# Encoder layers with neighbourhood, dilated and memory attention and a convolutional feed-forward

A Trainium2 kernel in Tile, and a series of changes to it. Each change is traced through the code, then its result is given.

For each layer the kernel normalises `x`, projects it with `w_in`, runs three attention branches (`a_head_job`, `b_job`, `m_head_job`), gates and sums them, and closes each sublayer with `sublayer_end`; a convolutional gated feed-forward follows the attention. Operands are split into a high and a low F32R part, and `mm3` multiplies them with three matmuls into PSUM. `Woven` runs Python generators as jobs on a modelled clock: `wv.tick()` interleaves their code with the main stream, `need` and `give` order them by flags, and `pe` chains all PE instructions in code order. SBUF tiles come from tagged slots in pools (`m`, `h`, `ka`, `y`, `acc`, `sq`, `sq2` and others), and the dependencies between engines follow from the tracked accesses to each tile. `sublayer_end` sums squares of its output tiles into `acc`, and `end_job` uses that sum to normalise each half and add it to `x`.

## The inputs

The reference program's inputs, by name, type and shape:

~~~text
x: float32 [1, 512, 1024]
mem: float32 [1, 256, 1024]
mem_norm_g: float32 [1024]
g_pre_mix: float32 [2, 1024]
w_in: float32 [2, 1024, 5632]
rpb_na: float32 [2, 6, 15, 31]
w_mem_kv: float32 [2, 1024, 512]
b_gate: float32 [2, 3, 1024]
w_br_a: float32 [2, 384, 1024]
w_br_b: float32 [2, 128, 1024]
w_br_m: float32 [2, 256, 1024]
w_out: float32 [2, 1024, 1024]
g_post_mix: float32 [2, 1024]
g_pre_ffn: float32 [2, 1024]
w_up: float32 [2, 1024, 5632]
conv_w: float32 [2, 3, 5632]
conv_b: float32 [2, 5632]
w_down: float32 [2, 2816, 1024]
g_post_ffn: float32 [2, 1024]
~~~

## The kernel

This version passes the check below.

~~~python
import heapq
import concourse.bass as bass
import concourse.tile as tile
from concourse import mybir
from concourse._compat import with_exitstack
F32 = mybir.dt.float32
F32R = mybir.dt.float32r
AF = mybir.ActivationFunctionType
ALU = mybir.AluOpType
AX = mybir.AxisListType
D_MODEL = 1024
SEQ = 512
GRID_W = 64
N_MEM = 256
NA_HEADS = 6
MEM_HEADS = 4
D_FF = 2816
KD = D_MODEL // 128
NIN = 44
NFF = D_FF // 128
RMS_EPS = 1e-6
BIG = 1e30
HALVES = (slice(0, 256), slice(256, 512))
FULL = slice(0, 512)
FIRST = (0, 3, 6, 1, 4, 7)
ORDER = mybir.DependencyInfo(mybir.DependencyClass.NoSync, mybir.DependencyReason.DATA)
V_PRE, V_POST, V_PREF, V_POSTF, V_BG, V_CW, V_CB = 0, 8, 16, 24, 32, 56, 188
V_N = 232
LAT_QK, LAT_SM, LAT_T = 1.0, 4.5, 1.5
STEP_A, STEP_B, STEP_M = 9.0, 12.0, 8.0
class Woven:
    def __init__(self, tc):
        self.tc, self.nc = tc, tc.nc
        self.clk, self.seq = 0.0, 0
        self.jobs, self.waiting, self.flags = [], [], set()
        self.prev, self.busy = None, False
    def pe(self, inst, cost):
        ins = inst.ins
        if self.prev is not None:
            self.tc.add_manual_dep(ins, self.prev.name, ORDER, reason="issue order")
        self.prev = ins
        self.clk += cost
    def spawn(self, gen, delay=0.0):
        self.seq += 1
        heapq.heappush(self.jobs, (self.clk + delay, self.seq, gen))
    def _step(self):
        due, _, gen = heapq.heappop(self.jobs)
        self.clk = max(self.clk, due)
        self.busy = True
        got = next(gen, None)
        self.busy = False
        if got is None:
            return
        if isinstance(got, str):
            if got in self.flags:
                self.spawn(gen)
            else:
                self.waiting.append((got, gen))
        else:
            self.spawn(gen, got)
    def tick(self):
        while not self.busy and self.jobs and self.jobs[0][0] <= self.clk:
            self._step()
    def give(self, flag):
        self.flags.add(flag)
        for f, gen in [w for w in self.waiting if w[0] == flag]:
            self.spawn(gen)
        self.waiting = [w for w in self.waiting if w[0] != flag]
    def need(self, *flags):
        for f in flags:
            while f not in self.flags:
                self._step()
@with_exitstack
def tile_hybrid_encoder(ctx, tc, xT, memT, memg, vecs, rpb, w_in, w_kv, w_bra, w_brb, w_brm,
                        w_out, w_up, w_down, c_ident, c_mask, c_tab0, c_tab1, out):
    nc = tc.nc
    depth = w_in.shape[0]
    const = ctx.enter_context(tc.tile_pool(name="const", bufs=1))
    wp = ctx.enter_context(tc.tile_pool(name="wp", bufs=3))
    mp = ctx.enter_context(tc.tile_pool(name="mp", bufs=38))
    hp = ctx.enter_context(tc.tile_pool(name="hp", bufs=16))
    tp = ctx.enter_context(tc.tile_pool(name="tp", bufs=2))
    sp = ctx.enter_context(tc.tile_pool(name="sp", bufs=12))
    ps_mm = ctx.enter_context(tc.tile_pool(name="ps_mm", bufs=3, space=bass.MemoryType.PSUM))
    ps_s = ctx.enter_context(tc.tile_pool(name="ps_s", bufs=2, space=bass.MemoryType.PSUM))
    ps_t = ctx.enter_context(tc.tile_pool(name="ps_t", bufs=2, space=bass.MemoryType.PSUM))
    ps_o = ctx.enter_context(tc.tile_pool(name="ps_o", bufs=1, space=bass.MemoryType.PSUM))
    uid, last_copy, last_act = [0], [None], [None]
    wv = Woven(tc)
    def nm(s):
        uid[0] += 1
        return f"{s}_{uid[0]}"
    def big(dt=F32R, shape=(128, 512)):
        return mp.tile(list(shape), dt, tag="m", name=nm("m"))
    def htile(dt=F32R, shape=(128, 512)):
        return hp.tile(list(shape), dt, tag="h", name=nm("h"))
    def ktile(dt=F32R, shape=(128, 512)):
        return tp.tile(list(shape), dt, tag="ka", name=nm("ka"), bufs=6)
    def ytile(shape=(128, 512)):
        return tp.tile(list(shape), F32, tag="y", name=nm("y"), bufs=8)
    def small(tag, bufs, shape=(128, 256)):
        return tp.tile(list(shape), F32, tag=tag, name=nm(tag), bufs=bufs)
    def smalls(n=2):
        return sp.tile([128, n], F32, tag="st", name=nm("st"))
    def mmbank(shape=(128, 512)):
        return ps_mm.tile(list(shape), F32, tag="mm", name=nm("mm"))
    def sbank(shape=(128, 512)):
        return ps_s.tile(list(shape), F32, tag="s", name=nm("s"))
    def tbank(shape=(128, 512)):
        return ps_t.tile(list(shape), F32, tag="pt", name=nm("pt"))
    def obank(p=64):
        return ps_o.tile([p, 512], F32, tag="o", name=nm("o"))
    def f32(ap):
        return ap.bitcast(F32)
    xs = [const.tile([128, 4, 512], F32, name=f"x{i}") for i in range(2)]
    x = [xs[k // 4][:, k % 4, :] for k in range(KD)]
    def load_x(half):
        for i in range(2):
            nc.sync.dma_start(out=xs[i][:, :, half], in_=xT[:, 4 * i:4 * i + 4, half])
    load_x(HALVES[0])
    ident = const.tile([128, 128], F32, name="ident")
    nc.scalar.dma_start(out=ident, in_=c_ident)
    vec = const.tile([128, depth, V_N], F32, name="vec")
    nc.scalar.dma_start(out=vec, in_=vecs)
    mg = const.tile([128, KD], F32, name="mg")
    nc.scalar.dma_start(out=mg, in_=memg)
    mean = const.tile([128, 1], F32, name="mean")
    nc.gpsimd.memset(mean, 1.0 / D_MODEL)
    ones = const.tile([128, 128], F32, name="ones")
    nc.gpsimd.memset(ones, 1.0)
    eps = const.tile([128, 1], F32, name="eps")
    nc.gpsimd.memset(eps, RMS_EPS)
    zero = const.tile([128, 8], F32, name="zero")
    nc.gpsimd.memset(zero, 0.0)
    mask = const.tile([128, 3, 256], F32, name="mask")
    nc.gpsimd.dma_start(out=mask, in_=c_mask)
    tab0 = const.tile([128, 2, 515], F32, name="tab0")
    nc.gpsimd.dma_start(out=tab0, in_=c_tab0)
    tab1 = const.tile([128, 2, 256], F32, name="tab1")
    nc.gpsimd.dma_start(out=tab1, in_=c_tab1)
    def split(src, hi, lo, eng=None):
        last_copy[0] = nc.scalar.copy(hi, src).ins
        (eng or nc.vector).tensor_sub(lo, src, f32(hi))
    def weights(src, K, C, slot=None, eng=None):
        raw = wp.tile([128, K, C], F32, tag="wraw", name=nm("wraw"))
        nc.sync.dma_start(out=raw, in_=src)
        if slot is None:
            hi = wp.tile([128, K, C], F32R, tag="whi", name=nm("whi"), bufs=2)
            lo = wp.tile([128, K, C], F32R, tag="wlo", name=nm("wlo"), bufs=2)
            split(raw, hi, lo, eng)
            return [(hi[:, k, :], lo[:, k, :]) for k in range(K)]
        n = 512 // C
        w = []
        for k in range(0, K, n):
            c = min(n, K - k)
            hi, lo = slot(F32R, (128, c, C)), slot(F32R, (128, c, C))
            split(raw[:, k:k + c, :], hi, lo, eng)
            w += [(hi[:, i, :], lo[:, i, :]) for i in range(c)]
        return w
    def mm(ps, a, b, first, last, cost):
        wv.pe(nc.tensor.matmul(ps, a, b, start=first, stop=last), cost)
    def mm3(ps, a, b, first, last, n=512):
        (ah, al), (bh, bl) = a, b
        cost = max(n, 256) / 2400.0
        mm(ps, ah, bh, first, False, cost)
        mm(ps, ah, bl, False, False, cost)
        mm(ps, al, bh, False, last, cost)
    def transposes(ps, srcs):
        for i, s in enumerate(srcs):
            wv.pe(nc.tensor.transpose(ps[:, 128 * i:128 * i + 128], s, ident), 0.11)
    def linear(ps, w, rhs, cols=FULL, c0=0, k0=0, total=None):
        n = len(w)
        total = total or n
        for k in range(n):
            mm3(ps, [t[:, c0:c0 + 128] for t in w[k]], [t[:, cols] for t in rhs[k0 + k]],
                k0 + k == 0, k0 + k == total - 1, cols.stop - cols.start)
            wv.tick()
    def transpose_split(srcs, slot=big):
        ps = tbank()
        transposes(ps, srcs)
        hi, lo = slot(), slot()
        split(ps, hi, lo)
        return hi, lo
    def sumsq_add(acc, src, first, slot=None):
        if first:
            nc.scalar.activation(acc, src, AF.Square)
        else:
            n = acc.shape[-1]
            sq = slot((128, 256)) if slot else small("sq2", 4) if n == 256 else small("sq", 1, (128, 512))
            nc.scalar.activation(sq, src, AF.Square)
            nc.vector.tensor_add(acc, acc, sq)
    def acctile():
        return small("acc", 2, (128, 512))
    def rstd_job(acc, n, box):
        nb = n // 128
        bank = tbank((128, n + nb))
        pr, pt = bank[:, 0:n], bank[:, n:n + nb]
        for b in range(nb):
            mm(pt[:, b:b + 1], acc[:, 128 * b:128 * b + 128], mean, True, True, 0.11)
        rs = smalls(nb)
        nc.scalar.activation(rs, pt, AF.Sqrt, bias=eps, scale=1.0)
        nc.vector.reciprocal(rs, rs)
        diag = small("h32", 4, (128, n))
        for b in range(nb):
            nc.vector.tensor_scalar_mul(diag[:, 128 * b:128 * b + 128], ident, rs[:, b:b + 1])
        yield 1.2
        mm(pr, ones, diag, True, True, n * 4 / 2400.0)
        box.append(pr)
    def normed(src, g, rs, hi, lo):
        h32 = small("h32", 4)
        nc.vector.scalar_tensor_tensor(out=h32, in0=src, scalar=g, in1=rs, op0=ALU.mult, op1=ALU.mult)
        split(h32, hi, lo)
    def pre_norm_job(l, goff, acc, hs, i):
        half, box = HALVES[i], []
        yield from rstd_job(acc[:, half], 256, box)
        for k in range(KD):
            normed(x[k][:, half], vec[:, l, goff + k:goff + k + 1], box[0], hs[k][0][:, half], hs[k][1][:, half])
        yield 1.2
        wv.give(f"h{l}.{goff}.{i}")
    def post_norm_tile(l, goff, m, ps, og, acc, cols, first):
        nc.scalar.activation(og[m][:, cols], ps, AF.Copy, scale=vec[:, l, goff + m:goff + m + 1])
        sumsq_add(acc[:, cols], ps, first)
    def end_job(l, goff, og, acc, acc2, i, then):
        half, box = HALVES[i], []
        yield 1.4
        yield from rstd_job(acc[:, half], 256, box)
        for k in range(KD):
            nc.vector.tensor_mul(og[k][:, half], og[k][:, half], box[0])
            nc.vector.tensor_add(x[k][:, half], x[k][:, half], og[k][:, half])
            if acc2 is not None:
                sumsq_add(acc2[:, half], x[k][:, half], k == 0)
            else:
                nc.sync.dma_start(out=out[:, k, half], in_=x[k][:, half])
        if then is not None:
            yield 9.0
            yield from then(i)
    def h_tiles():
        return [(htile(), htile()) for _ in range(KD)]
    def mem_norm_job(l, hm, slot):
        raws = []
        for k2 in range(KD // 2):
            t = slot(F32, (128, 2, N_MEM))
            nc.scalar.dma_start(out=t, in_=memT[:, 2 * k2:2 * k2 + 2, :])
            raws += [t[:, 0, :], t[:, 1, :]]
        acc = small("h32", 4)
        for k in range(KD):
            sumsq_add(acc, raws[k], k == 0)
        yield 14.0
        box = []
        yield from rstd_job(acc, N_MEM, box)
        for k in range(KD):
            t = slot(F32R, (128, 2, N_MEM))
            normed(raws[k], mg[:, k:k + 1], box[0], t[:, 0, :], t[:, 1, :])
            hm.append((t[:, 0, :], t[:, 1, :]))
        yield 1.2
        wv.give(f"mem{l}")
    def mem_v_job(l, ps, vm):
        vT = small("h32", 4)
        nc.scalar.copy(vT, ps)
        yield 0.7
        pt = tbank((128, 2, 128))
        transposes(pt.rearrange("p a b -> p (a b)"), [vT[:, 128 * j:128 * j + 128] for j in range(2)])
        t = big(F32R, (128, 2, 2, 128))
        split(pt, t[:, 0], t[:, 1])
        vm.append(t)
        wv.give(f"vm{l}.{len(vm)}")
    def mem_kv(l, hm, km, vm):
        wv.need(f"mem{l}")
        for m in range(4):
            w = weights(w_kv[l, m], KD, 128)
            ps = mmbank((128, N_MEM))
            linear(ps, w, hm, slice(0, N_MEM))
            if m < 2:
                t = big(F32R, (128, 2, N_MEM))
                split(ps, t[:, 0, :], t[:, 1, :])
                km.append(t)
            else:
                wv.spawn(mem_v_job(l, ps, vm), 0.5)
    def group_weights(srcs, engs):
        return [weights(s, KD, 128, big, e) for s, e in zip(srcs, engs)]
    def group_banks():
        return [mmbank(), mmbank(), sbank(), sbank(), obank(128), tbank()]
    def run_group(grp, hs, half, flag):
        wv.need(flag)
        ws, pss = grp
        for i in range(0, len(ws), 2):
            for k in range(KD):
                rhs = [t[:, half] for t in hs[k]]
                for w, ps in zip(ws[i:i + 2], pss[i:i + 2]):
                    mm3(ps[:, half], w[k], rhs, k == 0, k == KD - 1, 256)
                wv.tick()
    def proj(l, m, hs):
        w = weights(w_in[l, m], KD, 128)
        ps = mmbank()
        linear(ps, w, hs)
        return ps
    def v_job(vT, vs, flag):
        yield 1.0
        vs.append(transpose_split([vT[:, 128 * j:128 * j + 128] for j in range(4)]))
        yield 1.5
        wv.give(flag)
    def softmax_rows(P, S, negmax):
        den = smalls(1)
        nc.scalar.activation(P, S, AF.Exp, bias=negmax, scale=-1.0, accum_out=den)
        nc.vector.reciprocal(den, den)
        nc.vector.tensor_scalar_mul(P, P, den)
    def a_block(ap):
        return ap.rearrange("p (i b c) -> p b i c", i=8, b=4)
    def a_q(ps, qkv):
        hi, lo = big(), big()
        v4 = lambda t: t.rearrange("p (b i c) -> p b i c", b=4, i=8)
        split(a_block(ps), v4(hi), v4(lo))
        qkv[0].append((hi, lo))
    def a_k(ps, qkv):
        kk = [ktile(F32R, (128, 528)) for _ in range(2)]
        for t in kk:
            nc.gpsimd.tensor_copy(t[:, 0:8], zero)
            nc.gpsimd.tensor_copy(t[:, 520:528], zero)
        nc.scalar.activation(kk[0][:, 8:520], ps, AF.Copy, scale=-0.125)
        nc.vector.scalar_tensor_tensor(out=kk[1][:, 8:520], in0=ps, scalar=-0.125, in1=f32(kk[0][:, 8:520]),
                                       op0=ALU.mult, op1=ALU.subtract)
        qkv[1].append(kk)
    def a_v(ps, qkv, flag):
        vT = small("sq", 1, (128, 512))
        ps3 = ps.rearrange("p (r c) -> p r c", r=8)
        vv = vT.rearrange("p (j r c) -> p j r c", j=4, r=8)
        nc.scalar.copy(vv[:, 1:4], ps3[:, :, 8:56].rearrange("p r (j c) -> p j r c", j=3))
        nc.vector.tensor_copy(vv[:, 0, :, 8:16], ps3[:, :, 0:8])
        nc.vector.tensor_copy(vv[:, 0, :, 0:8], ps3[:, :, 56:64])
        wv.spawn(v_job(vT, qkv[2], flag))
    def kwin(t, b):
        ap = t[:, 16 * b:16 * b + 480]
        return bass.AP(ap.tensor, ap.offset, [list(ap.ap[0]), [16, 2], [64, 8], [1, 16]])
    def a_bias(l, h):
        n01, n2r = ytile((128, 2, 256)), ytile((128, 2, 256))
        raw = n2r[:, 1, :]
        nc.gpsimd.dma_start(out=raw, in_=rpb[l, h])
        neg = (n01[:, 0, :], n01[:, 1, :], n01[:, 1, :], n2r[:, 0, :])
        for c, n in ((0, neg[0]), (1, neg[1]), (2, neg[3])):
            nc.gpsimd.tensor_sub(n, mask[:, c, :], raw)
        return neg
    def a_head_job(l, h, qkv, neg, oa):
        qs, ks, vs = qkv
        pr, row = h // 2, 64 * (h % 2)
        qh, ql = (t[row:row + 64, :] for t in qs[pr])
        kh, kl = (t[row:row + 64, :] for t in ks[pr])
        P = []
        for bp in range(2):
            s = sbank((128, 2, 256))
            for b2 in range(2):
                b = 2 * bp + b2
                qsl = slice(128 * b, 128 * b + 128)
                mm3(s[:, b2, :], (qh[:, qsl], ql[:, qsl]), (kwin(kh, b), kwin(kl, b)), True, True, 256)
            S = ytile((128, 2, 256))
            for b2 in range(2):
                b = 2 * bp + b2
                m = smalls(1)
                nc.vector.tensor_tensor_reduce(out=S[:, b2, :], in0=s[:, b2, :], in1=neg[b],
                                               op0=ALU.add, op1=ALU.min, accum_out=m, scale=1.0, scalar=3e38)
                softmax_rows(S[:, b2, :], S[:, b2, :], m)
                P.append(S[:, b2, :])
            yield LAT_QK if bp == 0 else LAT_SM
        vh, vl = vs[pr]
        c0, c1 = slice(0, 128), slice(128, 256)
        t0 = transpose_split([P[0][:, c0], P[3][:, c1], P[0][:, c1], P[1][:, c0]])
        yield 0.6
        t1 = transpose_split([P[1][:, c1], P[2][:, c0], P[2][:, c1], P[3][:, c0]])
        yield LAT_T
        po = obank()
        po2 = po.rearrange("p (b q) -> p b q", b=4)
        order = ((0, t0, 0, po2[:, 0:4:3, :]), (1, t0, 256, po[:, 0:256]),
                 (2, t1, 0, po[:, 128:384]), (3, t1, 256, po[:, 256:512]))
        order = (order[0], order[2], order[1], order[3])
        for j, t, off, dst in order:
            vsl = slice(128 * j + row, 128 * j + row + 64)
            rhs = [u[:, off:off + 256] for u in t]
            if j == 0:
                rhs = [u.rearrange("p (b q) -> p b q", b=2) for u in rhs]
            mm3(dst, (vh[:, vsl], vl[:, vsl]), rhs, j == 0, j == 3, 256)
        if h % 2 == 0:
            oa.append((big(), big()))
        dh, dl = oa[pr]
        src = po2.rearrange("p b (i c) -> p b i c", i=8)
        a, b_ = a_block(dh[row:row + 64, :]), a_block(dl[row:row + 64, :])
        nc.scalar.copy(a, src)
        nc.vector.tensor_sub(b_, src, f32(a))
        yield 1.5
        wv.give(f"oa{l}.{h}")
    def b_cls(ap):
        return ap.rearrange("p (j r) -> p r j", r=4)
    def r3(t):
        return t.rearrange("p (r j) -> p r j", r=4)
    def b_q(ps, qkv):
        hi, lo = big(), big()
        nc.scalar.activation(r3(hi), b_cls(ps), AF.Copy, scale=-0.125)
        nc.vector.scalar_tensor_tensor(out=r3(lo), in0=b_cls(ps), scalar=-0.125, in1=f32(r3(hi)),
                                       op0=ALU.mult, op1=ALU.subtract)
        qkv[0].append((hi, lo))
    def b_k(g, ps, qkv):
        hi, lo = big(), big()
        if g == 0:
            split(ps, hi, lo)
        else:
            split(b_cls(ps), r3(hi), r3(lo))
        qkv[1].append((hi, lo))
    def b_v(g, ps, qkv, flag):
        vT = small("sq", 1, (128, 512))
        if g == 0:
            nc.scalar.copy(vT, ps)
        else:
            nc.scalar.copy(r3(vT), b_cls(ps))
        wv.spawn(v_job(vT, qkv[2], flag))
    def b_job(l, sl, cp, qkv, po, ob):
        qs, ks, vs = qkv
        row = 64 * sl
        P, S1 = [], ytile((128, 2, 256))
        for c2 in range(2):
            r = 2 * cp + c2
            rsl = slice(128 * r, 128 * r + 128)
            S = ytile()
            s0 = sbank()
            mm3(s0, [t[row:row + 64, rsl] for t in qs[0]], [t[row:row + 64, :] for t in ks[0]], True, True)
            m0, m1 = smalls(1), smalls(1)
            nc.vector.tensor_tensor_reduce(out=S, in0=s0, in1=tab0[:, sl, 3 - r:515 - r],
                                           op0=ALU.add, op1=ALU.min, accum_out=m0, scale=1.0, scalar=3e38)
            s1 = sbank((128, 2, 128))
            for g in (1, 2):
                mm3(s1[:, g - 1, :], [t[row:row + 64, rsl] for t in qs[g]], [t[row:row + 64, rsl] for t in ks[g]],
                    True, True, 128)
            nc.vector.tensor_tensor_reduce(out=S1[:, c2, :], in0=s1.rearrange("p a b -> p (a b)"), in1=tab1[:, sl, :],
                                           op0=ALU.add, op1=ALU.min, accum_out=m1, scale=1.0, scalar=3e38)
            nc.vector.tensor_tensor(out=m0, in0=m0, in1=m1, op=ALU.min)
            d0, d1 = smalls(1), smalls(1)
            nc.scalar.activation(S, S, AF.Exp, bias=m0, scale=-1.0, accum_out=d0)
            nc.scalar.activation(S1[:, c2, :], S1[:, c2, :], AF.Exp, bias=m0, scale=-1.0, accum_out=d1)
            nc.vector.tensor_add(d0, d0, d1)
            nc.vector.reciprocal(d0, d0)
            nc.vector.tensor_scalar_mul(S, S, d0)
            nc.vector.tensor_scalar_mul(S1[:, c2, :], S1[:, c2, :], d0)
            P.append([S[:, 128 * i:128 * i + 128] for i in range(4)]
                     + [S1[:, c2, 128 * i:128 * i + 128] for i in range(2)])
            yield LAT_QK if c2 == 0 else LAT_SM
        tt = []
        for i in range(3):
            tt.append(transpose_split([P[c2][2 * i + a] for a in range(2) for c2 in range(2)]))
            yield 0.6 if i < 2 else LAT_T
        for kt in range(4):
            vsl = slice(128 * kt + row, 128 * kt + row + 64)
            off = 256 * (kt % 2)
            mm3(po[:, 256 * cp:256 * cp + 256], [t[:, vsl] for t in vs[0]], [t[:, off:off + 256] for t in tt[kt // 2]],
                kt == 0 and cp == 0, False, 256)
        for g in (1, 2):
            for c2 in range(2):
                r = 2 * cp + c2
                vsl = slice(128 * r + row, 128 * r + row + 64)
                off = 256 * (g - 1) + 128 * c2
                mm3(po[:, 128 * r:128 * r + 128], [t[:, vsl] for t in vs[g]], [t[:, off:off + 128] for t in tt[2]],
                    False, cp == 1 and g == 2 and c2 == 1, 128)
        if cp == 1:
            dh, dl = ob
            src = r3(po)
            a, b_ = b_cls(dh[row:row + 64, :]), b_cls(dl[row:row + 64, :])
            nc.scalar.copy(a, src)
            nc.vector.tensor_sub(b_, src, f32(a))
            yield 1.5
            wv.give(f"ob{l}.{sl}")
    def m_q(ps, qm):
        hi, lo = ktile(), ktile()
        nc.scalar.activation(hi, ps, AF.Copy, scale=-0.125)
        nc.vector.scalar_tensor_tensor(out=lo, in0=ps, scalar=-0.125, in1=f32(hi), op0=ALU.mult, op1=ALU.subtract)
        qm.append((hi, lo))
    def m_head_job(l, h, qm, km, vm, om):
        pr, row = h // 2, 64 * (h % 2)
        kk = [km[pr][row:row + 64, i, :] for i in range(2)]
        P = []
        for qp in range(2):
            s = sbank((128, 2, 256))
            for q2 in range(2):
                qsl = slice(128 * (2 * qp + q2), 128 * (2 * qp + q2) + 128)
                mm3(s[:, q2, :], [t[row:row + 64, qsl] for t in qm[pr]], kk, True, True, 256)
            m = smalls(2)
            nc.vector.tensor_reduce(out=m, in_=s, op=ALU.min, axis=AX.X)
            S = ytile((128, 2, 256))
            for q2 in range(2):
                softmax_rows(S[:, q2, :], s[:, q2, :], m[:, q2:q2 + 1])
                P.append(S[:, q2, :])
            yield LAT_QK if qp == 0 else LAT_SM
        tt = []
        for kt in range(2):
            tt.append(transpose_split([P[q][:, 128 * kt:128 * kt + 128] for q in range(4)]))
            yield 0.6 if kt == 0 else LAT_T
        po = obank()
        for kt in range(2):
            mm3(po, (vm[pr][:, 0, kt, row:row + 64], vm[pr][:, 1, kt, row:row + 64]), tt[kt], kt == 0, kt == 1)
        if h % 2 == 0:
            om.append((big(), big()))
        dh, dl = om[pr]
        split(po, dh[row:row + 64, :], dl[row:row + 64, :])
        yield 1.5
        wv.give(f"om{l}.{h}")
    def attention_job(l, qkva, qkvb, qm, km, vm, oa, ob, om):
        neg = a_bias(l, 0)
        for h in range(NA_HEADS):
            yield f"va{l}.{h // 2}"
            nxt = a_bias(l, h + 1) if h + 1 < NA_HEADS else None
            wv.spawn(a_head_job(l, h, qkva, neg, oa))
            neg = nxt
            yield STEP_A
        for g in range(3):
            yield f"vb{l}.{g}"
        yield f"oa{l}.5"
        ob.append((ktile(), ktile()))
        for sl in range(2):
            po = obank()
            for cp in range(2):
                wv.spawn(b_job(l, sl, cp, qkvb, po, ob[0]))
                yield STEP_B
            yield f"ob{l}.{sl}"
        yield f"qm{l}"
        for h in range(MEM_HEADS):
            wv.spawn(m_head_job(l, h, qm, km, vm, om))
            yield STEP_M
    def gated(l, br, m, hs, wbr, c0, ob, acc):
        psg = proj(l, 20 + 8 * br + m, hs)
        gs = ytile()
        c = V_BG + 8 * br + m
        last_act[0] = nc.scalar.activation(gs, psg, AF.Sigmoid, bias=vec[:, l, c:c + 1], scale=1.0).ins
        psb = mmbank()
        linear(psb, wbr, ob, FULL, c0)
        if br == 0:
            nc.vector.tensor_mul(acc[m], psb, gs)
        else:
            nc.vector.tensor_mul(gs, psb, gs)
            nc.gpsimd.tensor_add(acc[m], acc[m], gs)
    def conv(l, m, ps):
        y = ytile()
        col = lambda o: vec[:, l, o + m:o + m + 1]
        nc.scalar.activation(y, ps, AF.Identity, bias=col(V_CB), scale=col(V_CW + 44))
        nc.vector.scalar_tensor_tensor(out=y[:, 1:512], in0=ps[:, 0:511], scalar=col(V_CW), in1=y[:, 1:512],
                                       op0=ALU.mult, op1=ALU.add)
        nc.vector.scalar_tensor_tensor(out=y[:, 0:511], in0=ps[:, 1:512], scalar=col(V_CW + 88), in1=y[:, 0:511],
                                       op0=ALU.mult, op1=ALU.add)
        return y
    def sublayer_end(l, goff, w_of, rhs, n_half, then):
        with tc.issue_after(last_act[0]):
            nc.scalar.activation(smalls(1), eps, AF.Sqrt)
        og = [ytile() for _ in range(KD)]
        acc = acctile()
        acc2 = acctile() if then is not None else None
        n0 = KD - n_half
        total = len(rhs)
        def one(m, ps, parts, cols, first):
            k0 = 0
            for w in parts:
                w = w()
                linear(ps, w, rhs, cols, 0, k0, total)
                k0 += len(w)
            post_norm_tile(l, goff, m, ps, og, acc, cols, first)
        for m in range(n0):
            one(m, mmbank(), w_of(m, None), FULL, m == 0)
        ws = {m: [p() for p in w_of(m, m - n0)] for m in range(n0, KD)}
        for i, half in enumerate(HALVES):
            for m in (range(n0, KD) if i == 0 else range(KD - 1, n0 - 1, -1)):
                one(m, mmbank()[:, :256], [lambda w=w: w for w in ws[m]], half, m == (0, KD - 1)[i] and n0 == 0)
            wv.spawn(end_job(l, goff, og, acc, acc2, i, None if then is None else (lambda i: then(acc2, i))))
    V, G = nc.vector, nc.gpsimd
    acc2 = acctile()
    warm = smalls(1)
    nc.scalar.activation(warm, eps, AF.Sqrt)
    for k in range(KD):
        sumsq_add(acc2[:, HALVES[0]], x[k][:, HALVES[0]], k == 0, ytile)
    hs = h_tiles()
    wv.spawn(pre_norm_job(0, V_PRE, acc2, hs, 0))
    gw = group_weights([w_in[0, m] for m in FIRST[:2]], (V, G))
    load_x(HALVES[1])
    wv.need(f"h0.{V_PRE}.0")
    with tc.issue_after(last_copy[0]):
        for k in range(KD):
            sumsq_add(acc2[:, HALVES[1]], x[k][:, HALVES[1]], k == 0, ytile)
    wv.spawn(pre_norm_job(0, V_PRE, acc2, hs, 1), 4.0)
    gw += group_weights([w_in[0, m] for m in FIRST[2:]], (V, G, V, G))
    hm = []
    wv.spawn(mem_norm_job(0, hm, big), 6.0)
    km, vm = [], []
    for l in range(depth):
        pss = group_banks()
        for i in range(2):
            run_group((gw, pss), hs, HALVES[i], f"h{l}.{V_PRE}.{i}")
        if l == 0:
            mem_kv(l, hm, km, vm)
        qkva, qkvb, qm, oa, ob, om = ([], [], []), ([], [], []), [], [], [], []
        wv.spawn(attention_job(l, qkva, qkvb, qm, km, vm, oa, ob, om))
        for pr in range(3):
            for i, evac in enumerate((a_q, a_k, a_v)):
                ps = pss[3 * pr + i] if pr < 2 else proj(l, 3 * i + pr, hs)
                evac(ps, qkva, *([f"va{l}.{pr}"] if i == 2 else []))
        for g in range(3):
            if g > 0:
                wv.need(f"oa{l}.{2 * g - 1}")
            b_q(proj(l, 9 + g, hs), qkvb)
            b_k(g, proj(l, 12 + g, hs), qkvb)
            b_v(g, proj(l, 15 + g, hs), qkvb, f"vb{l}.{g}")
        wv.need(f"oa{l}.5")
        for i in range(2):
            m_q(proj(l, 18 + i, hs), qm)
        wv.give(f"qm{l}")
        acc = [None] * KD
        for m in range(KD):
            if m == 4:
                wv.need(f"ob{l}.1")
            acc[m] = big(F32)
            gated(l, 0, m, hs, weights(w_bra[l, m], 3, 128, big), 0, oa, acc)
        for m in range(KD):
            if m % 4 == 0:
                wb = weights(w_brb[l, m // 4], 1, 512, big)
            gated(l, 1, m, hs, wb, 128 * (m % 4), ob, acc)
        wv.need(*[f"om{l}.{h}" for h in range(MEM_HEADS)])
        ms = []
        for m in range(KD):
            if m % 2 == 0:
                wb = weights(w_brm[l, m // 2], 2, 256, big)
            gated(l, 2, m, hs, wb, 128 * (m % 2), om, acc)
            hi, lo = big(), big()
            split(acc[m], hi, lo)
            ms.append((hi, lo))
        up = (0, 22, 1, 23, 2, 24)
        hs = h_tiles()
        sublayer_end(l, V_POST, lambda m, i: [lambda: weights(w_out[l, m], KD, 128, (None, None, ktile, big)[min(i, 3)])],
                     ms, 8, lambda a, i, l=l, hs=hs: pre_norm_job(l, V_PREF, a, hs, i))
        gw = group_weights([w_up[l, m] for m in up], (G,) * 6)
        pss = group_banks()
        for i in range(2):
            run_group((gw, pss), hs, HALVES[i], f"h{l}.{V_PREF}.{i}")
        fs = []
        for j in range(NFF):
            ys = []
            for half in range(2):
                m = j + NFF * half
                if m in up:
                    ps = pss[up.index(m)]
                else:
                    w = weights(w_up[l, m], KD, 128)
                    ps = mmbank()
                    linear(ps, w, hs)
                ys.append(conv(l, m, ps))
            last_act[0] = nc.scalar.activation(ys[0], ys[0], AF.Gelu_apprx_tanh).ins
            nc.vector.tensor_mul(ys[0], ys[0], ys[1])
            hi, lo = (big(), big()) if j < 19 else (ktile(), ktile())
            split(ys[0], hi, lo)
            fs.append((hi, lo))
        def w_of(m, i):
            return [lambda p0=p0, pn=pn: weights(w_down[l, m, :, p0:p0 + pn, :], pn, 128,
                                                 htile if i is not None and (i == 1 or p0 == 16) else None)
                    for p0, pn in ((0, 8), (8, 8), (16, 6))]
        if l == depth - 1:
            sublayer_end(l, V_POSTF, w_of, fs, 2, None)
            while wv.jobs:
                wv._step()
        else:
            hm, km, vm = [], [], []
            wv.spawn(mem_norm_job(l + 1, hm, htile))
            box = []
            def then(a, i, l=l, box=box):
                if i == 0:
                    box.extend(h_tiles())
                return pre_norm_job(l + 1, V_PRE, a, box, i)
            sublayer_end(l, V_POSTF, w_of, fs, 1, then)
            mem_kv(l + 1, hm, km, vm)
            gw = group_weights([w_in[l + 1, m] for m in FIRST], (G,) * 6)
            wv.need(f"h{l + 1}.{V_PRE}.0")
            hs = box
def _consts():
    import numpy as np
    f32 = np.float32
    ident = np.eye(128, dtype=f32)
    mask = np.empty((3, 128, 256), f32)
    for n, b in enumerate((0, 1, 3)):
        c = 16 * b + np.arange(16)
        kc = 16 * b - 8 + np.arange(32)
        start = np.clip(c - 8, 0, GRID_W - 16)[:, None]
        ok = (kc[None, :] >= start) & (kc[None, :] < start + 16)
        ok = np.broadcast_to(ok.reshape(1, 16, 2, 1, 16), (8, 16, 2, 8, 16)).reshape(128, 256)
        mask[n] = np.where(ok, 0.0, BIG)
    mask = np.ascontiguousarray(mask.transpose(1, 0, 2))
    slopes = (f32(2.0) ** (-f32(8.0) * np.arange(1, 7, dtype=f32) / f32(6.0))).astype(f32)
    j = np.arange(128)
    dj = j[:, None] - j[None, :]
    tab0 = np.empty((128, 2, 515), f32)
    tab1 = np.empty((128, 2, 2, 128), f32)
    for s in range(2):
        d = np.abs(np.arange(515)[None, :] - 3 - 4 * j[:, None])
        tab0[:, s] = np.where(d <= 64, slopes[s] * d.astype(f32), BIG)
        d = np.abs(4 * dj).astype(f32)
        tab1[:, s, 0] = np.where(np.abs(dj) <= 64, slopes[2 + s] * d, BIG)
        tab1[:, s, 1] = np.where(dj % 4 == 0, slopes[4 + s] * d, BIG)
    return {"c_ident": ident, "c_mask": mask,
            "c_tab0": tab0, "c_tab1": tab1.reshape(128, 2, 256)}
def _layout(inputs):
    import numpy as np
    g = {k: np.asarray(v) for k, v in inputs.items()}
    L = g["w_in"].shape[0]
    def tiles(w, c):
        d, n = w.shape[1:]
        return np.ascontiguousarray(w.reshape(L, d // 128, 128, n // c, c).transpose(0, 3, 2, 1, 4))
    def cols(v):
        return v.reshape(L, -1, 128)
    a = {}
    a["xT"] = np.ascontiguousarray(g["x"][0].T.reshape(KD, 128, SEQ).transpose(1, 0, 2))
    a["memT"] = np.ascontiguousarray(g["mem"][0].T.reshape(KD, 128, N_MEM).transpose(1, 0, 2))
    a["memg"] = np.ascontiguousarray(g["mem_norm_g"].reshape(KD, 128).T)
    vec = np.concatenate([cols(g["g_pre_mix"]), cols(g["g_post_mix"]), cols(g["g_pre_ffn"]), cols(g["g_post_ffn"]),
                          cols(g["b_gate"]), cols(g["conv_w"]), cols(g["conv_b"])], axis=1)
    a["vecs"] = np.ascontiguousarray(vec.transpose(2, 0, 1))
    pad = np.zeros((L, NA_HEADS, 15, 31 + 32), g["rpb_na"].dtype)
    pad[..., 16:47] = g["rpb_na"]
    i, cc, t, r, c = np.ogrid[:8, :16, :2, :8, :16]
    a["rpb"] = np.ascontiguousarray(pad[:, :, r - i + 7, 16 * t + c - 8 - cc + 31].reshape(L, NA_HEADS, 128, 256))
    a["w_in"] = tiles(g["w_in"], 128)
    a["w_kv"] = tiles(g["w_mem_kv"], 128)
    a["w_bra"] = tiles(g["w_br_a"], 128)
    a["w_brb"] = tiles(g["w_br_b"], 512)
    a["w_brm"] = tiles(g["w_br_m"], 256)
    a["w_out"] = tiles(g["w_out"], 128)
    a["w_up"] = tiles(g["w_up"], 128)
    a["w_down"] = tiles(g["w_down"], 128)
    a.update(_consts())
    return a
_INS = ["xT", "memT", "memg", "vecs", "rpb", "w_in", "w_kv", "w_bra", "w_brb", "w_brm", "w_out", "w_up", "w_down",
        "c_ident", "c_mask", "c_tab0", "c_tab1"]
def kernel(**inputs):
    import numpy as _np
    import concourse.bacc as _bacc
    import concourse.tile as _tile
    from concourse import mybir as _mybir
    from concourse.bass_utils import run_bass_kernel_spmd as _run
    nc = _bacc.Bacc("TRN2", target_bir_lowering=False, num_devices=1)
    laid = _layout(inputs)
    arrays, args = {}, []
    for name in _INS:
        a = laid[name]
        arrays[f"in_{name}_dram"] = a
        args.append(nc.dram_tensor(f"in_{name}_dram", a.shape, _mybir.dt.from_np(a.dtype), kind="ExternalInput").ap())
    args.append(nc.dram_tensor("out_0_dram", (128, KD, SEQ), F32, kind="ExternalOutput").ap())
    with _tile.TileContext(nc) as tc:
        tile_hybrid_encoder(tc, *args)
    r = _run(nc, [arrays], core_ids=[0])
    got = r.results[0]["out_0_dram"]
    return _np.ascontiguousarray(got.transpose(1, 0, 2).reshape(D_MODEL, SEQ).T)[None]
~~~

## The check

Each version is built for the chip and then run in the instruction-level simulator with its race detector on. The run must end, and the outputs must be finite and agree with the reference within bounds. A version can fail by a data race (a PSUM bank conflict among them), a semaphore race, a deadlock, NaN or inf, wrong values, a read of memory that it has not written, or a refusal by the build. The simulator fills memory that was never written with NaN and refuses most reads of bytes that still belong to an earlier tile. Tile gives a tile its slot at its first write; tiles of one tag take their slots in the order in which the code first writes them, while other ready work may be reordered; a deadlock over slots is found when the kernel is built.

## Change 1, to the kernel above

~~~diff
--- before.py
+++ after.py
@@ -625,8 +625,8 @@
             ms.append((hi, lo))
         up = (0, 22, 1, 23, 2, 24)
         hs = h_tiles()
-        sublayer_end(l, V_POST, lambda m, i: [lambda: weights(w_out[l, m], KD, 128, (None, None, ktile, big)[min(i, 3)])],
-                     ms, 8, lambda a, i, l=l, hs=hs: pre_norm_job(l, V_PREF, a, hs, i))
+        sublayer_end(l, V_POST, lambda m, i: [lambda: weights(w_out[l, m], KD, 128, big if i is not None and i >= 2 else None)],
+                     ms, 6, lambda a, i, l=l, hs=hs: pre_norm_job(l, V_PREF, a, hs, i))
         gw = group_weights([w_up[l, m] for m in up], (G,) * 6)
         pss = group_banks()
         for i in range(2):
@@ -643,7 +643,7 @@
                     ps = mmbank()
                     linear(ps, w, hs)
                 ys.append(conv(l, m, ps))
-            last_act[0] = nc.scalar.activation(ys[0], ys[0], AF.Gelu_apprx_tanh).ins
+            nc.scalar.activation(ys[0], ys[0], AF.Gelu_apprx_tanh)
             nc.vector.tensor_mul(ys[0], ys[0], ys[1])
             hi, lo = (big(), big()) if j < 19 else (ktile(), ktile())
             split(ys[0], hi, lo)
~~~

The `w_out` call of `sublayer_end` now runs two output tiles at full width and six in halves, with other weight slots, and the Gelu is no longer recorded in `last_act`. Two things are to be checked: whether the `whi` and `wlo` slots come free for the held weights of m = 2 and 3, and whether `acc` is started in both halves before anything is added to it.

`whi` and `wlo` have two slots each. The full-width loop runs m = 0 and 1, and `one` traces each weight pair and its 24 matmuls before the next pair is made. `ws` then writes m = 2 and 3, which take the slots of m = 0 and 1. Those earlier matmuls precede them in the chain of `pe` and wait only on earlier tiles and banks. No job stepped by `wv.tick()` here calls `weights`, so m = 2 and 3 can stay held through both halves. For m = 4 to 7 the slot is `big`: 16 tiles beside the 16 of `ms`, within 38.

With `n_half` 6, `n0` is 2. `one(m, mmbank(), w_of(m, None), FULL, m == 0)` makes m = 0 a Square into all 512 columns of `acc`. In the halves `m == (0, KD - 1)[i] and n0 == 0` is False throughout, so m = 2 to 7 add to written columns.

`last_act` still holds the last Sigmoid of `gated`, traced before both calls, so the edge of the Sqrt points backwards.

Verdict: it passes the check.

Result: the version passed the check.

## Change 2, to the kernel above

~~~diff
--- before.py
+++ after.py
@@ -186,7 +186,7 @@
             nc.scalar.activation(acc, src, AF.Square)
         else:
             n = acc.shape[-1]
-            sq = slot((128, 256)) if slot else small("sq2", 4) if n == 256 else small("sq", 1, (128, 512))
+            sq = slot((128, 256)) if slot else small("sq2", 3) if n == 256 else small("sq", 1, (128, 512))
             nc.scalar.activation(sq, src, AF.Square)
             nc.vector.tensor_add(acc, acc, sq)
     def acctile():
~~~

The change lowers the number of slots of tag `sq2`, the 256-column scratch tile in `sumsq_add`, from four to three. Two things are to be checked: whether each `sq2` tile is released by its own `tensor_add` without waiting for a later `sq2` write, and whether the first writes of `sq2` from `post_norm_tile`, `end_job` and `mem_norm_job` can proceed in code order with three slots.

A `sq2` tile has one writer, `nc.scalar.activation(sq, src, AF.Square)`, and one reader, `nc.vector.tensor_add(acc, acc, sq)`. `sumsq_add` contains no `yield` and no `wv.tick()`, so the two are traced back to back before any other job can ask for a `sq2` tile. The add needs its own Square and the earlier value of `acc`, both earlier in the code. Its tile is therefore released without any later `sq2` write, and a fourth Square waits for its slot only on the add of the first.

The callers' inputs are also earlier work. `post_norm_tile` squares a bank after its matmuls, and `end_job` squares `x` after its `tensor_add`. `mem_norm_job` squares `raws`, which in layer 0 take `big` slots beside the 24 tiles of `gw`, 28 of 38. In later layers they take `h` slots, freed by the `w_up` matmuls traced before `wv.spawn(mem_norm_job(l + 1, hm, htile))`. Every wait of a first `sq2` write points backwards in the code, so no circle forms with three slots, and `tp` shrinks by 1 KiB.

Verdict: it passes the check.

Result: the version passed the check.

## Change 3, on top of change 2

~~~diff
--- before.py
+++ after.py
@@ -85,7 +85,7 @@
     ps_s = ctx.enter_context(tc.tile_pool(name="ps_s", bufs=2, space=bass.MemoryType.PSUM))
     ps_t = ctx.enter_context(tc.tile_pool(name="ps_t", bufs=2, space=bass.MemoryType.PSUM))
     ps_o = ctx.enter_context(tc.tile_pool(name="ps_o", bufs=1, space=bass.MemoryType.PSUM))
-    uid, last_copy, last_act = [0], [None], [None]
+    uid, last_copy = [0], [None]
     wv = Woven(tc)
     def nm(s):
         uid[0] += 1
@@ -217,9 +217,9 @@
             normed(x[k][:, half], vec[:, l, goff + k:goff + k + 1], box[0], hs[k][0][:, half], hs[k][1][:, half])
         yield 1.2
         wv.give(f"h{l}.{goff}.{i}")
-    def post_norm_tile(l, goff, m, ps, og, acc, cols, first):
+    def post_norm_tile(l, goff, m, ps, og, acc, cols):
         nc.scalar.activation(og[m][:, cols], ps, AF.Copy, scale=vec[:, l, goff + m:goff + m + 1])
-        sumsq_add(acc[:, cols], ps, first)
+        sumsq_add(acc[:, cols], ps, m == 0)
     def end_job(l, goff, og, acc, acc2, i, then):
         half, box = HALVES[i], []
         yield 1.4
@@ -321,7 +321,7 @@
                                        op0=ALU.mult, op1=ALU.subtract)
         qkv[1].append(kk)
     def a_v(ps, qkv, flag):
-        vT = small("sq", 1, (128, 512))
+        vT = small("vt", 1, (128, 512))
         ps3 = ps.rearrange("p (r c) -> p r c", r=8)
         vv = vT.rearrange("p (j r c) -> p j r c", j=4, r=8)
         nc.scalar.copy(vv[:, 1:4], ps3[:, :, 8:56].rearrange("p r (j c) -> p j r c", j=3))
@@ -404,7 +404,7 @@
             split(b_cls(ps), r3(hi), r3(lo))
         qkv[1].append((hi, lo))
     def b_v(g, ps, qkv, flag):
-        vT = small("sq", 1, (128, 512))
+        vT = small("vt", 1, (128, 512))
         if g == 0:
             nc.scalar.copy(vT, ps)
         else:
@@ -524,7 +524,7 @@
         psg = proj(l, 20 + 8 * br + m, hs)
         gs = ytile()
         c = V_BG + 8 * br + m
-        last_act[0] = nc.scalar.activation(gs, psg, AF.Sigmoid, bias=vec[:, l, c:c + 1], scale=1.0).ins
+        nc.scalar.activation(gs, psg, AF.Sigmoid, bias=vec[:, l, c:c + 1], scale=1.0)
         psb = mmbank()
         linear(psb, wbr, ob, FULL, c0)
         if br == 0:
@@ -542,26 +542,24 @@
                                        op0=ALU.mult, op1=ALU.add)
         return y
     def sublayer_end(l, goff, w_of, rhs, n_half, then):
-        with tc.issue_after(last_act[0]):
-            nc.scalar.activation(smalls(1), eps, AF.Sqrt)
         og = [ytile() for _ in range(KD)]
         acc = acctile()
         acc2 = acctile() if then is not None else None
         n0 = KD - n_half
         total = len(rhs)
-        def one(m, ps, parts, cols, first):
+        def one(m, ps, parts, cols):
             k0 = 0
             for w in parts:
                 w = w()
                 linear(ps, w, rhs, cols, 0, k0, total)
                 k0 += len(w)
-            post_norm_tile(l, goff, m, ps, og, acc, cols, first)
+            post_norm_tile(l, goff, m, ps, og, acc, cols)
         for m in range(n0):
-            one(m, mmbank(), w_of(m, None), FULL, m == 0)
+            one(m, mmbank(), w_of(m, None), FULL)
         ws = {m: [p() for p in w_of(m, m - n0)] for m in range(n0, KD)}
         for i, half in enumerate(HALVES):
             for m in (range(n0, KD) if i == 0 else range(KD - 1, n0 - 1, -1)):
-                one(m, mmbank()[:, :256], [lambda w=w: w for w in ws[m]], half, m == (0, KD - 1)[i] and n0 == 0)
+                one(m, mmbank()[:, :256], [lambda w=w: w for w in ws[m]], half)
             wv.spawn(end_job(l, goff, og, acc, acc2, i, None if then is None else (lambda i: then(acc2, i))))
     V, G = nc.vector, nc.gpsimd
     acc2 = acctile()
@@ -643,7 +641,7 @@
                     ps = mmbank()
                     linear(ps, w, hs)
                 ys.append(conv(l, m, ps))
-            last_act[0] = nc.scalar.activation(ys[0], ys[0], AF.Gelu_apprx_tanh).ins
+            nc.scalar.activation(ys[0], ys[0], AF.Gelu_apprx_tanh)
             nc.vector.tensor_mul(ys[0], ys[0], ys[1])
             hi, lo = (big(), big()) if j < 19 else (ktile(), ktile())
             split(ys[0], hi, lo)
~~~

The change drops `last_act` and the early Sqrt, moves both `vT` tiles to a new tag `vt`, and replaces the `first` argument by `m == 0`. Two things are to be checked: whether the added `vt` slot fits in SBUF beside the other pools, and whether m = 0 is the first tile summed into each half of `acc` in every call of `sublayer_end`.

`vT` is [128, 512] F32, so `vt` adds 2 KiB. `tp` then holds `ka` 12.375, `y` 16, `acc` 4, `sq` 2, `sq2` 3, `h32` 4 and `vt` 2, which is 43.375 KiB per partition. `wp` takes 28, `mp` 76, `hp` 32, `sp` 0.375 and, at two layers, `const` 27.9, leaving `tp` about 43.7 of the about 208 KiB that the Trainium skill (SBUF — State Buffer) calls usable. The tag fits.

The `w_out` call passes `ms, 8`, so `n0` is 0 and the full-width loop makes no trip. The first half walks m from 0, and its Square writes columns 0 to 255 of `acc`. The second half walks `range(KD - 1, n0 - 1, -1)` and begins with m = 7. `m == 0` is False there, so `sumsq_add` runs `nc.vector.tensor_add(acc, acc, sq)` on columns 256 to 511, which nothing has written.

That add reads uninitialised memory. m = 0 comes last and its Square would replace the seven sums before it, so on a chip too this half would keep one tile's squares out of eight.

Verdict: it reads memory that it has not written, or goes out of bounds.

Result: the version read memory that it had not written, or went out of bounds.

~~~text
RuntimeError: Attempt to read data for sbuf tensor acc_792_3713 (id: 646) accessed memory that's uninitialized
~~~

## Change 4, on top of change 1

~~~diff
--- before.py
+++ after.py
@@ -85,7 +85,7 @@
     ps_s = ctx.enter_context(tc.tile_pool(name="ps_s", bufs=2, space=bass.MemoryType.PSUM))
     ps_t = ctx.enter_context(tc.tile_pool(name="ps_t", bufs=2, space=bass.MemoryType.PSUM))
     ps_o = ctx.enter_context(tc.tile_pool(name="ps_o", bufs=1, space=bass.MemoryType.PSUM))
-    uid, last_copy, last_act = [0], [None], [None]
+    uid, last_copy = [0], [None]
     wv = Woven(tc)
     def nm(s):
         uid[0] += 1
@@ -186,7 +186,7 @@
             nc.scalar.activation(acc, src, AF.Square)
         else:
             n = acc.shape[-1]
-            sq = slot((128, 256)) if slot else small("sq2", 4) if n == 256 else small("sq", 1, (128, 512))
+            sq = slot((128, 256)) if slot else small("sq2", 3) if n == 256 else small("sq", 1, (128, 512))
             nc.scalar.activation(sq, src, AF.Square)
             nc.vector.tensor_add(acc, acc, sq)
     def acctile():
@@ -217,9 +217,9 @@
             normed(x[k][:, half], vec[:, l, goff + k:goff + k + 1], box[0], hs[k][0][:, half], hs[k][1][:, half])
         yield 1.2
         wv.give(f"h{l}.{goff}.{i}")
-    def post_norm_tile(l, goff, m, ps, og, acc, cols, first):
+    def post_norm_tile(l, goff, m, ps, og, acc, cols):
         nc.scalar.activation(og[m][:, cols], ps, AF.Copy, scale=vec[:, l, goff + m:goff + m + 1])
-        sumsq_add(acc[:, cols], ps, first)
+        sumsq_add(acc[:, cols], ps, m == 0)
     def end_job(l, goff, og, acc, acc2, i, then):
         half, box = HALVES[i], []
         yield 1.4
@@ -321,7 +321,7 @@
                                        op0=ALU.mult, op1=ALU.subtract)
         qkv[1].append(kk)
     def a_v(ps, qkv, flag):
-        vT = small("sq", 1, (128, 512))
+        vT = small("vt", 1, (128, 512))
         ps3 = ps.rearrange("p (r c) -> p r c", r=8)
         vv = vT.rearrange("p (j r c) -> p j r c", j=4, r=8)
         nc.scalar.copy(vv[:, 1:4], ps3[:, :, 8:56].rearrange("p r (j c) -> p j r c", j=3))
@@ -404,7 +404,7 @@
             split(b_cls(ps), r3(hi), r3(lo))
         qkv[1].append((hi, lo))
     def b_v(g, ps, qkv, flag):
-        vT = small("sq", 1, (128, 512))
+        vT = small("vt", 1, (128, 512))
         if g == 0:
             nc.scalar.copy(vT, ps)
         else:
@@ -524,7 +524,7 @@
         psg = proj(l, 20 + 8 * br + m, hs)
         gs = ytile()
         c = V_BG + 8 * br + m
-        last_act[0] = nc.scalar.activation(gs, psg, AF.Sigmoid, bias=vec[:, l, c:c + 1], scale=1.0).ins
+        nc.scalar.activation(gs, psg, AF.Sigmoid, bias=vec[:, l, c:c + 1], scale=1.0)
         psb = mmbank()
         linear(psb, wbr, ob, FULL, c0)
         if br == 0:
@@ -542,26 +542,24 @@
                                        op0=ALU.mult, op1=ALU.add)
         return y
     def sublayer_end(l, goff, w_of, rhs, n_half, then):
-        with tc.issue_after(last_act[0]):
-            nc.scalar.activation(smalls(1), eps, AF.Sqrt)
         og = [ytile() for _ in range(KD)]
         acc = acctile()
         acc2 = acctile() if then is not None else None
         n0 = KD - n_half
         total = len(rhs)
-        def one(m, ps, parts, cols, first):
+        def one(m, ps, parts, cols):
             k0 = 0
             for w in parts:
                 w = w()
                 linear(ps, w, rhs, cols, 0, k0, total)
                 k0 += len(w)
-            post_norm_tile(l, goff, m, ps, og, acc, cols, first)
+            post_norm_tile(l, goff, m, ps, og, acc, cols)
         for m in range(n0):
-            one(m, mmbank(), w_of(m, None), FULL, m == 0)
+            one(m, mmbank(), w_of(m, None), FULL)
         ws = {m: [p() for p in w_of(m, m - n0)] for m in range(n0, KD)}
         for i, half in enumerate(HALVES):
             for m in (range(n0, KD) if i == 0 else range(KD - 1, n0 - 1, -1)):
-                one(m, mmbank()[:, :256], [lambda w=w: w for w in ws[m]], half, m == (0, KD - 1)[i] and n0 == 0)
+                one(m, mmbank()[:, :256], [lambda w=w: w for w in ws[m]], half)
             wv.spawn(end_job(l, goff, og, acc, acc2, i, None if then is None else (lambda i: then(acc2, i))))
     V, G = nc.vector, nc.gpsimd
     acc2 = acctile()
~~~

The change removes `last_act` and the early Sqrt, takes one slot from `sq2`, gives both `vT` tiles the tag `vt`, and starts the sum at `m == 0`. Two things are to be checked: whether m = 0 reaches each half of `acc` before any other tile in every call of `sublayer_end`, and whether the `vt` slot fits in SBUF beside the other pools.

`sublayer_end` is called with `n_half` 6 for `w_out`, and with 2 in the last layer or 1 otherwise for `w_down`, so `n0` is 2, 6 or 7. In every call the first trip of `for m in range(n0)` is m = 0 with `FULL`, and `sumsq_add(acc[:, cols], ps, m == 0)` writes all 512 columns of `acc` with one Square. The halves use only m from `n0` to 7 in either direction. They add to written columns, and m = 0 never returns to overwrite a sum.

`tp` holds `ka` 12.375, `y` 16, `acc` 4, `sq` 2, `sq2` 3, `h32` 4 and `vt` 2, which is 43.375 KiB per partition. `wp` takes 28, `mp` 76, `hp` 32 and, at two layers, `const` 27.9. Of the 208 KiB that the Trainium skill (SBUF — State Buffer) calls usable, 44.1 remain for `tp`, and `sp` needs only twelve tiny tiles.

Each `sq2` tile is read by the add traced right after its Square, so three slots pass on in order. Every line that set or read `last_act` is gone.

Verdict: it passes the check.

Result: the version passed the check.

## Change 5, on top of change 4

~~~diff
--- before.py
+++ after.py
@@ -572,9 +572,8 @@
     gw = group_weights([w_in[0, m] for m in FIRST[:2]], (V, G))
     load_x(HALVES[1])
     wv.need(f"h0.{V_PRE}.0")
-    with tc.issue_after(last_copy[0]):
-        for k in range(KD):
-            sumsq_add(acc2[:, HALVES[1]], x[k][:, HALVES[1]], k == 0, ytile)
+    for k in range(KD):
+        sumsq_add(acc2[:, HALVES[1]], x[k][:, HALVES[1]], k == 0, ytile)
     wv.spawn(pre_norm_job(0, V_PRE, acc2, hs, 1), 4.0)
     gw += group_weights([w_in[0, m] for m in FIRST[2:]], (V, G, V, G))
     hm = []
~~~

The change removes the `issue_after(last_copy[0])` block around the sums of squares of the second half of `x`, leaving the loop itself as it was. Two things are to be checked: whether each `pre_norm_job` reads its half of `acc2` only after that half's sums, and whether the Squares, if issued earlier, can still get their `y` slots and their `load_x` data without a circular wait.

`wv.need(f"h0.{V_PRE}.0")` traces the first `pre_norm_job` to its end before the loop. That job reads `acc[:, half]` on columns 0 to 255, after the first half's sums, while the loop writes columns 256 to 511. The second job is spawned after the loop, so its matmuls against `mean` are traced behind one Square and seven adds into its half, and the tracked accesses make them wait. The removed block only gave the Squares a place in issue order on the Scalar engine and guarded no data.

Each half takes seven `ytile` scratch tiles, and tag `y` has eight slots. The second half's first one takes the eighth slot, and the other six wait for adds of the first half, which need only first-half Squares, the adds before them and the first `load_x`. `load_x(HALVES[1])` writes columns of `xs` that no earlier instruction touches. On the queue of `nc.sync` only two `wraw` loads stand between the two `load_x` calls, and both fill fresh slots of three. Neither the slots nor the data depend on a later Scalar instruction, so an earlier Square closes no circle.

Verdict: it passes the check.

Result: the version passed the check.

## Change 6, on top of change 4

~~~diff
--- before.py
+++ after.py
@@ -321,7 +321,7 @@
                                        op0=ALU.mult, op1=ALU.subtract)
         qkv[1].append(kk)
     def a_v(ps, qkv, flag):
-        vT = small("vt", 1, (128, 512))
+        vT = small("sq", 1, (128, 512))
         ps3 = ps.rearrange("p (r c) -> p r c", r=8)
         vv = vT.rearrange("p (j r c) -> p j r c", j=4, r=8)
         nc.scalar.copy(vv[:, 1:4], ps3[:, :, 8:56].rearrange("p r (j c) -> p j r c", j=3))
~~~

The change moves the `vT` tile of `a_v` from tag `vt` to tag `sq`, which `sumsq_add` also uses, while `b_v` keeps `vt`. Two things are to be checked: whether the transposes of `v_job` can release the single `sq` slot without waiting for the next `a_v` write, and whether full-width squares in `sumsq_add` take that slot only after the last `vT` is read.

For pr = 0 and 1 `a_v` evacuates `pss[2]` and `pss[5]` with no `wv.tick()` between, so the second `vT` write is traced before the first tile's transposes and waits for them. Those four transposes run from ticks inside `proj(l, 2, hs)`. They read the first `vT` and `ident` and write a `pt` bank. Of the two `pt` banks `pss[5]` holds one, and the other serves the transposes once any `mem_v_job` ahead has split its own tile out of it. The matmuls ahead of them in the `pe` chain need an `mm` bank, which `a_q` frees by reading `pss[0]`. Nothing here needs the waiting write, so the slot is released.

Full-width squares arise in `sublayer_end`, after the main code has needed every `om` flag. `attention_job` reaches those heads only past `yield f"va{l}.{h // 2}"` for all six heads, and `v_job` gives these flags after its transposes. All three `vT` reads are therefore traced before the first such Square, and each Square into a `sq` tile is followed at once by its add, which frees `sq` for the next layer.

Both tags already exist at 2 KiB each, so `tp` keeps its size.

Verdict: it passes the check.

Result: the version passed the check.
